# A change to a kernel

A Trainium2 kernel in raw Bass. Each change is traced through the code before it is run; then its result is given, and at the end why.

## The inputs

From the reference program:

~~~python
D_MODEL = 1024
BATCH = 1
SEQ = 256
DEPTH = 2
GRID_W = 64
CTX_LEN = 256
N_MIXERS = 4
BLOCK = 128
WINDOW = 128
WIN_HEADS = 16
WIN_KV = 4
WIN_HD = 64
AX_HEADS = 8
AX_KV = 2
AX_HD = 128
ML_HEADS = 4
ML_DK = 128
ML_DV = 256
ML_CHUNK = 128
D_FF = 2816
ROPE_THETA = 10000.0
EPS = 1e-6
NEG = -1e30
DEPTH_2 = 1
HEAD_DIM = 64
N_NSA_HEADS = 8
N_NSA_KV = 2
NSA_GROUP = N_NSA_HEADS // N_NSA_KV
N_FOX_HEADS = 8
D_NSA = N_NSA_HEADS * HEAD_DIM
D_FOX = N_FOX_HEADS * HEAD_DIM
D_MIX = D_NSA + D_FOX
D_KV = N_NSA_KV * HEAD_DIM
D_PROJ = D_NSA + 6 * D_KV + 3 * N_NSA_HEADS + 3 * D_FOX + N_FOX_HEADS
CMP_BLOCK = 32
CMP_STRIDE = 16
CMP_HIDDEN = 128
SEL_BLOCK = 64
SEL_TOPK = 16
WINDOW_2 = 512
Q_BLOCK = 128
N_EXPERTS = 32
TOP_K = 4
D_FF_2 = D_MODEL
SWIGLU_LIMIT = 7.0
SWIGLU_ALPHA = 1.702
PLE_DIM = 256
NEG_2 = -1e30
FORCED_SCORE = 1e9
_drawn_inputs = setup_inputs
def setup_inputs(seed=0):
    out = dict(first_inputs(seed))
    for name, value in second_inputs(seed + 1).items():
        if name != "x":
            out[name + "_2"] = value
    return out
def setup_inputs(seed=0):
    import zlib
    import numpy as np
    out = dict(_drawn_inputs(seed))
    spreads = {}
    factors = {'win_q_norm': 4.206,
     'win_k_norm': 3.993,
     'win_sink': 8.0,
     'pe_cmp_k_2': 3.532,
     'b_router_2': 3.022,
     'b_up_2': 8.0,
     'b_down_2': 8.0,
     'ln_ple_2': 150.082,
     'ln_f_2': 22.85}
    for name, (base, spread) in spreads.items():
        noise = np.random.default_rng([zlib.crc32(name.encode()), seed]).standard_normal(out[name].shape)
        drawn = base * np.exp(spread * noise) if base else spread * noise
        out[name] = jnp.asarray(drawn.astype(out[name].dtype))
    for name, factor in factors.items():
        out[name] = (out[name] * factor).astype(out[name].dtype)
    return out
~~~

## The kernel

This version passes the check below. Parts that the changes do not touch are left out, as marked.

~~~python
from contextlib import ExitStack
import numpy as np
import concourse.bass as bass
from concourse import mybir
F32 = mybir.dt.float32
F32R = mybir.dt.float32r
I32 = mybir.dt.int32
ALU = mybir.AluOpType
ACT = mybir.ActivationFunctionType
AX_X = mybir.AxisListType.X
P = 128
D = 1024
KC = D // P
T = 256
TT = 2 * T
# ... lines 16 to 20 left out
WIN_HEADS, WIN_KV, HD = 16, 4, 64
# ... lines 22 to 25 left out
CMP_BLOCK, CMP_STRIDE, CMP_HIDDEN = 32, 16, 128
NCMP = (T - CMP_BLOCK) // CMP_STRIDE + 1
BLOCKS = 2 * NCMP + 1
NE, TOP_K = 32, 4
CAP = 64
# ... lines 31 to 35 left out
CELLS = 6
# ... lines 37 to 49 left out
TAB = {}
# ... lines 51 to 53 left out
    TAB[_name] = (_n, _w)
    _n += _w
NTAB = _n
# ... lines 57 to 74 left out
    plan, last, loads, at = {}, [None] * CELLS, [0] * CELLS, 0
# ... lines 76 to 96 left out
        at = (at + items) % CELLS
# ... lines 98 to 103 left out
NORMS = [dict(T=TT, shift=True, ready=None), dict(T=T, shift=True, ready=H_UPDATES["win_out"]),
# ... lines 105 to 120 left out
def build(nc, wdense, wmoe, small_d, tab_d, tab2_d, x_d, ctx_d, p_d, wg_d, wr_d, bup_d, bdown_d, out_d):
    with ExitStack() as stack:
        def sb(name, shape, dt=F32):
            return stack.enter_context(nc.sbuf_tensor(name, shape, dt))
        def sem(name):
            return stack.enter_context(nc.semaphore(name))
        ring = sb("ring", [P, MCELLS * CELL])
        ring_at = nc.sbuf_base - MCELLS * CELL * 4
        hT = sb("hT", [P, KC, TT])
        aT_ = sb("aT", [P, KC * TT])
        aT_at = nc.sbuf_base - KC * TT * 4
        A = sb("A", [P, 11264])
        A_at = nc.sbuf_base - 11264 * 4
        W = sb("W", [P, 3072])
# ... lines 135 to 137 left out
        tab = sb("tab", [P, NTAB])
# ... lines 139 to 147 left out
        ps = stack.enter_context(nc.psum_tensor("ps", [P, 8, 512], F32))
        def vec(name, a=0, b=None):
            o, w = SMALL[name]
            return small[:, o + a:o + (w if b is None else b)]
# ... lines 152 to 154 left out
        ident = table("ident")
# ... lines 156 to 166 left out
        def placed(name, at, size, parts=P):
# ... lines 168 to 193 left out
        def wait(e, s, value):
            if not isinstance(value, int) or value > 0:
                e.wait_ge(s, value)
# ... lines 197 to 227 left out
        def used(name, k, i):
# ... lines 229 to 236 left out
            if name in ("down0", "down1"):
                S = ffs[int(name[-1])]
# ... lines 239 to 248 left out
            if name == "gate":
# ... lines 250 to 253 left out
        q2 = A[:, 0:2048].rearrange("p (c k t) -> p c k t", c=4, k=2)
        kd2 = A[:, 2048:3072].rearrange("p (g k t) -> p g k t", g=2, k=2)
        kf2 = A[:, 3072:4096].rearrange("p (c t) -> p c t", c=4)
        kvc = A[:, 4096:5120].rearrange("p (k g t) -> p k g t", k=2, g=2)
        vsw = A[:, 5120:5632].rearrange("p (s n) -> p s n", s=2)
# ... lines 259 to 274 stand in the diff
            return tab2[:, o + a:o + (w if b is None else b)]
        tab2_in, gw_in, in_proj, in_copied = sem("tab2_in"), sem("gw_in"), sem("in_proj"), sem("in_copied")
# ... lines 277 to 283 stand in the diff
            return ring[:, k * CELL:(k + 2) * CELL].rearrange("p (q k h n) -> p k h q n", q=2, k=4, h=2)
        def down_cells(k):
# ... lines 286 to 327 left out
        wT_out, wT_ready = sem("wT_out"), sem("wT_ready")
        bias_out, bias_ready = sem("bias_out"), sem("bias_ready")
# ... lines 330 to 332 left out
        moe = {k: sem("moe_" + k) for k in MOE_SEMS}
        moe_landed = [sem(f"moe_landed{k}") for k in range(MCELLS)]
        def since(M, name):
            a, b, c = MOE_SEMS[name]
            return (a + PASSES * b + c) * M
# ... lines 338 to 345 stand in the diff
            with e.If(n > 0):
                body()
        def passes(e, M, body):
            if M == main:
                with e.Fori(0, PASSES) as p:
                    body(p, p)
            else:
                with e.Fori(0, LATER) as r:
                    with e.Fori(0, NE) as x:
# ... lines 355 to 362 left out
        def _(sp):
# ... lines 364 to 388 left out
            sp.dma_start(gw[:, 0], wg_d).then_inc(gw_in, 16)
            sp.dma_start(gw[:, 1], wr_d).then_inc(gw_in, 16)
            stream("w_in")
            sp.wait_ge(ffs[1]["down"], KC)
# ... lines 393 to 399 stand in the diff
            sp.dma_start(b_down, bdown_d).then_inc(bias_in, 16)
            sp.dma_start(hT[:, 0:2, T:TT], p_d).then_inc(p_in, 16)
            def load_cell(k, e):
                sp.dma_start(ring[:, k * CELL:(k + 1) * CELL], wmoe[ORDER[k] + e * MCELLS]).then_inc(moe_landed[k], 16)
            def expert_weights():
                for k in range(MCELLS):
                    if k < CELLS:
                        sp.wait_ge(*free(*PLAN["moe"]["first"][k]["before"]))
                    elif k == CELLS:
                        sp.wait_ge(w_out_done, KC)
# ... lines 410 to 436 left out
        def _(pool):
# ... lines 438 to 444 left out
            def ffn(L, Tn):
                S = ffs[L]
                act = ff.rearrange("p (c t) -> p c t", c=FC)
                with pool.Fori(0, 2) as i:
                    for j in range(11):
                        jj = i * 11 + j
                        b = j % 2
                        pool.wait_ge(S["silu"], jj + 1)
# ... lines 453 to 481 stand in the diff
                act.dma_start(small[:], small_d).then_inc(consts_in, 16)
                act.dma_start(tab[:], tab_d).then_inc(consts_in, 16)
                act.wait_ge(consts_in, 32)
                act.wait_ge(conds_ready, 1)
                act.activation(conds[:, :, 2:4], vec("cond").rearrange("p (k s) -> p k s", k=KC), ACT.Silu).then_inc(conds_ready, 1)
            def ada_copy(g):
                act.wait_ge(ada_out, 2 * g + 2)
                wait(act, ada_turned, g)
                act.activation(ada_rows, ps[:, 7, :], ACT.Copy).then_inc(ada_copied, 1)
# ... lines 491 to 504 left out
            def norm(n, src=None, before=lambda: None):
                x = NORMS[n]
                Tn, G = x["T"], x["groups"]
                src = hT if src is None else src
# ... lines 509 to 519 left out
                if x["split"]:
                    layer, which = n // 2, n % 2
                    for c in range(KC):
                        for s in range(Tn // T):
                            act.wait_ge(norm_scaled, x["scaled0"] + c * (Tn // T) + s + 1)
                            cols = slice(s * T, (s + 1) * T)
# ... lines 526 to 550 left out
            def win_attention():
                def exps(c):
                    for b in range(2):
                        st = stats[:, 32 * (c % 2):32 * (c % 2) + 32]
                        act.wait_ge(att_nm, 2 * c + b + 1)
                        for s in range(2):
                            L = winL[c % 2][:, b, s, :]
                            act.activation(L, L, ACT.Exp, bias=st[:, 4 + 2 * b + s:5 + 2 * b + s],
                                           accum_out=st[:, 8 + 2 * b + s:9 + 2 * b + s]).then_inc(att_e, 1)
                        act.activation(st[:, 12 + 2 * b:14 + 2 * b], st[:, 4 + 2 * b:6 + 2 * b], ACT.Exp,
                                       bias=vec("sink", 2 * c + b, 2 * c + b + 1)).then_inc(att_e, 1)
                def copies(c):
                    if c >= 1:
                        act.wait_ge(att_o, c)
                    for b in range(2):
                        for s in range(2):
                            act.wait_ge(att_t, 4 * c + 2 * b + s + 1)
                            act.activation(winPT[b][:, :, s * P:(s + 1) * P], ps[:, 4 + s, :].rearrange("p (k q) -> p k q", k=4),
                                           ACT.Copy).then_inc(att_pt, 1)
                def finish(c):
                    act.wait_ge(att_o, c + 1)
                    act.activation(aL[:, c, :], ps[:, 6, 0:T], ACT.Copy).then_inc(att_out, 1)
# ... lines 573 to 581 left out
            def ffn(L, Tn):
                S = ffs[L]
                bring_in(ACT.Silu, L)
                with act.Fori(0, 2) as i:
                    for j in range(11):
                        jj, b = i * 11 + j, j % 2
                        for s in range(2):
                            act.wait_ge(S["up"], jj * 2 + s + 1)
                            act.wait_ge(S["act"], jj - 1 if j else jj)
                            act.activation(ffn_buf(s, b, Tn), ps[:, 2 * b + s, 0:Tn], ACT.Copy,
                                           scale=conv(L, 1, s)[:, bass.ds(jj, 1)]).then_inc(S["center"], 1)
# ... lines 593 to 610 left out
            def block2_in():
                for f in range(16):
# ... lines 613 to 615 left out
                    src = ps[:, f % 4, 0:T]
# ... lines 617 to 630 left out
            def gates2():
                act.wait_ge(tm_proj, 4)
                act.wait_ge(gate_x, 1)
                act.activation(gates, ps[:, 7, 0:64].rearrange("p (s n) -> p s n", s=2)[:, :, 0:24], ACT.Sigmoid).then_inc(gate_a, 1)
                act.wait_ge(gate_x, 1)
                act.activation(gtmp[:, 16:32], gtmp[:, 0:16], ACT.Abs).then_inc(gate_a, 1)
                act.wait_ge(gate_a, 2)
                act.activation(gtmp[:, 32:48], gtmp[:, 16:32], ACT.Exp, scale=-1.0).then_inc(gate_a, 1)
                act.wait_ge(gate_a, 3)
                act.activation(gtmp[:, 48:64], gtmp[:, 32:48], ACT.Ln, bias=1.0).then_inc(gate_a, 1)
# ... lines 641 to 677 stand in the diff
                    act.activation(xt[:, i // 2, (i % 2) * 512:(i % 2 + 1) * 512], ps[:, 1 + i, :], ACT.Copy).then_inc(x_ready, 1)
            def route():
                act.wait_ge(route_x, ROUTE_EXP)
                for s in range(2):
                    act.activation(ew[:, s, :], lgx[:, s, 0:NE], ACT.Exp, bias=rst[:, s:s + 1]).then_inc(route_e, 1)
# ... lines 683 to 754 left out
        def _(dve):
# ... lines 756 to 841 left out
            def win_attention():
                def scores(c):
                    st = stats[:, 32 * (c % 2):32 * (c % 2) + 32]
                    dve.wait_ge(att_s, c + 1)
                    if c >= 2:
                        dve.wait_ge(att_t, 4 * (c - 1))
                    for b in range(2):
                        dve.memset(st[:, 30:31], 0.0)
                        for s in range(2):
                            dve.tensor_tensor_reduce(winL[c % 2][:, b, s, :], ps[:, 2 * b + s, :], table("band", s * TT, (s + 1) * TT), 1.0, -3e38,
                                                     ALU.add, ALU.max, st[:, 2 * b + s:2 * b + s + 1]).then_inc(att_l, 1)
                        dve.wait_ge(att_l, 4 * c + 2 * b + 2)
                        dve.tensor_scalar(st[:, 4 + 2 * b:6 + 2 * b], st[:, 2 * b:2 * b + 2], vec("sink", 2 * c + b, 2 * c + b + 1), -1.0,
                                          ALU.max, ALU.mult).then_inc(att_nm, 1)
                def sums(c):
                    st = stats[:, 32 * (c % 2):32 * (c % 2) + 32]
                    dve.wait_ge(att_e, 6 * c + 6)
                    dve.tensor_tensor(st[:, 16:20], st[:, 8:12], st[:, 12:16], ALU.add).then_inc(att_inv, 1)
                    dve.wait_ge(att_inv, 2 * c + 1)
                    dve.reciprocal(st[:, 20:24], st[:, 16:20]).then_inc(att_inv, 1)
                    dve.wait_ge(att_inv, 2 * c + 2)
                    for b in range(2):
                        for s in range(2):
                            L = winL[c % 2][:, b, s, :]
                            dve.tensor_scalar(L, L, st[:, 20 + 2 * b + s:21 + 2 * b + s], None, ALU.mult).then_inc(att_p, 1)
# ... lines 867 to 885 left out
            def ffn(L, Tn, after=None):
                S = ffs[L]
# ... lines 888 to 934 left out
            def block2_in():
                def step(ins):
                    ins.then_inc(gate_x, 1)
# ... lines 938 to 943 left out
                for k in range(2):
                    dve.wait_ge(tm_proj, 2 + k)
                    dve.tensor_copy(vf2[:, :, k * T:(k + 1) * T], ps[:, 5 + k, :].rearrange("p (s n) -> p s n", s=2)).then_inc(tm_copied, 1)
# ... lines 947 to 949 left out
                dve.tensor_tensor(as2(0), z, vec("b_fg").unsqueeze(1).broadcast_to([P, 2, 8]), ALU.add).then_inc(gate_x, 1)
                dve.wait_ge(gate_x, 1)
                dve.tensor_scalar(gtmp[:, 64:80], gtmp[:, 0:16], 0.0, None, ALU.min).then_inc(gate_x, 1)
# ... lines 953 to 1025 stand in the diff
                    dve.tensor_tensor(hT[:, n, 0:T], src(n), hT[:, n, 0:T], ALU.add).then_inc(h_updated, 1)
            def route():
                n = [0]
                def step(ins):
                    n[0] += 1
                    ins.then_inc(route_x, 1)
                def own():
                    dve.wait_ge(route_x, n[0])
                step(dve.memset(lgx[:, :, NE:NE + 8], -3e38))
# ... lines 1035 to 1071 left out
            def spill():
                n = [0]
                def step(ins):
                    n[0] += 1
                    ins.then_inc(spill_x, 1)
                def own():
                    dve.wait_ge(spill_x, n[0])
# ... lines 1079 to 1111 left out
            def experts(M):
# ... lines 1113 to 1117 left out
                def one(p, e):
# ... lines 1119 to 1121 left out
                    for s in range(2):
                        ins = dve.tensor_scalar(ohw[:, s, :].rearrange("p (h n) -> p h n", h=2), slot2, where[:, s, bass.ds(p, 1)], wt[:, s, bass.ds(e, 1)],
                                                ALU.is_equal, ALU.mult)
                    ins.then_inc(moe["ohw"], 1)
                    for j in range(2):
                        at = since(M, "glu") + p * 8 + 4 * j
# ... lines 1128 to 1179 left out
            norm(3)
            first_two(3, "up1")
            ffn(1, T, "w_in")
# ... lines 1183 to 1190 stand in the diff
            norm(5, oT2)
            for k in range(2, 4):
                split_item("w_out", k)
# ... lines 1194 to 1209 left out
        def _(pe):
# ... lines 1211 to 1216 left out
            def split_tile(out, name, k, half, a_hi, a_lo, signal, i=0):
                x = NORMS[dict(qkv=0, up0=1, sc_in=2, up1=3, w_in=4, w_out=5, gate=7)[name]]
                n, b, cols = split_count(name, k, i), k % 2, slice(half * P, half * P + P)
# ... lines 1220 to 1316 left out
                def scores(c):
                    g = c // 2
                    if c >= 1:
                        pe.wait_ge(att_l, 4 * c)
                    for s in range(2):
                        for b in range(2):
                            half = slice(64 * b, 64 * b + 64)
                            mm = pe.matmul(ps[:, 2 * b + s, :], qall[half, c, s * P:(s + 1) * P], kd[half, g * TT:(g + 1) * TT],
                                           start=True, stop=True)
                    mm.then_inc(att_s, 1)
                def transposes(c):
                    for b in range(2):
                        for s in range(2):
                            n = 4 * c + 2 * b + s
                            pe.wait_ge(att_p, n + 1)
                            if n >= 2:
                                pe.wait_ge(att_pt, n - 1)
                            for k in range(4):
                                mm = pe.transpose(ps[:, 4 + s, k * P:(k + 1) * P], winL[c % 2][:, b, s, k * P:(k + 1) * P], ident)
                            mm.then_inc(att_t, 1)
                def outputs(c):
                    g = c // 2
                    pe.wait_ge(att_pt, 4 * c + 4)
                    if c >= 1:
                        pe.wait_ge(att_out, c)
                    for k in range(4):
                        for b in range(2):
                            mm = pe.matmul(ps[64 * b:64 * b + 64, 6, 0:T], vall[:, k, g * HD:(g + 1) * HD], winPT[b][:, k, :],
                                           start=(k == 0), stop=(k == 3))
                    mm.then_inc(att_o, 1)
# ... lines 1347 to 1391 left out
            def short_conv():
                for n in range(24):
                    m, kind = n // 3, n % 3
# ... lines 1395 to 1400 left out
            def block2_in():
# ... lines 1402 to 1404 left out
                for item in range(11):
                    if item in (2, 9, 10):
                        bank = {2: 4, 9: 5, 10: 6}[item]
                        split_tokens([ps[:, bank, s * T:(s + 1) * T] for s in range(2)], "w_in", item, aL_hi, aL_lo, tm_proj)
                        continue
                    for half in range(2):
                        if f >= 4:
                            pe.wait_ge(in_copied, copied[f - 4])
# ... lines 1413 to 1417 left out
                                       start=(k == 0), stop=(k == KC - 1))
                mm.then_inc(tm_proj, 1)
# ... lines 1420 to 1501 stand in the diff
                        mm = pe.matmul(ps[:, 0, s * NE:(s + 1) * NE], aL[:, k, s * P:(s + 1) * P], gw[:, 1, k, :],
                                       start=(k == 0), stop=(k == KC - 1))
                mm.then_inc(route_proj, 1)
                for i in range(4):
                    for k in range(4):
                        c = (i % 2) * 4 + k
                        mm = pe.transpose(ps[:, 1 + i, k * P:(k + 1) * P], aL[:, c, (i // 2) * P:(i // 2 + 1) * P], ident)
# ... lines 1509 to 1515 left out
            def turn_weights():
                pe.wait_ge(bias_in, 48)
                for c in range(8):
                    q, h, gl = c // 4, c // 2 % 2, c % 2
                    at = q * 512 + gl * 256 + h * P
# ... lines 1521 to 1532 left out
            def experts(M):
# ... lines 1534 to 1550 left out
                def combine(p):
                    pe.wait_ge(moe["ohT"], since(M, "ohT") + p + 1)
                    pe.wait_ge(moe["y"], since(M, "y") + p + 1)
                    for n in range(4):
                        for h in range(2):
                            rows, f = slice(h * CAP, (h + 1) * CAP), 4 * h + n
# ... lines 1557 to 1602 left out
                    split_tile(ps[:, n % 4, T:TT], "gate", n // 2, n % 2, aL_hi, aL_lo, ple_proj)
# ... lines 1604 to 1638 left out
    tiles = [w[:, a:b].reshape(D, -1, P) for a, b in parts]
    return np.stack(tiles, axis=2).reshape(D, -1)
# ... lines 1641 to 1660 left out
    inv = ROPE_THETA ** (-np.arange(freqs, dtype=np.float32) / np.float32(freqs))
# ... lines 1662 to 1670 left out
    dist = q - np.arange(T)[None, None, :]
    put2("dist", np.where(dist >= 0, -dist, FAR))
    put2("causal", np.where(dist >= 0, 0.0, NEG))
    dist = q - (np.arange(16)[None, None, :] * CMP_STRIDE + CMP_BLOCK - 1)
# ... lines 1675 to 1701 left out
    put("w_cmp2_k", np.tile(i["w_cmp2_k_2"][0], (1, 2)))
# ... lines 1703 to 1725 left out
    tab, tab2 = _tables()
# ... lines 1727 to 1746 left out
~~~

## The check

Each version is built for the chip and then run in the instruction-level simulator with its race detector on. The run must end, and the outputs must be finite and agree with the reference within bounds. A version can fail by a data race, a semaphore race, a deadlock, NaN or inf, wrong values, a read of memory that it has not written, or a refusal by the build. The simulator fills memory that was never written with NaN and refuses most reads of bytes that still belong to an earlier tile. The race detector takes semaphore waits and drains, with what follows from them, as order. Queue order serves between TensorE's matmuls and transposes, except in the row-tile case below; on another engine it does not order a compute instruction's write after an earlier compute instruction's read, whatever the distance. It also counts as data races, when nothing orders them, two engines on one PSUM bank and 32-partition quadrant, reads included; two matmuls from different row tiles of one tiling mode into one bank and quadrant; and two Pool instructions in which different Q7 cores both read or both write the same 16 partitions, the cores being counted from each operand's start partition. A wait on an engine's compute instruction covers its earlier compute instructions. Most reads of SBUF or PSUM bytes last written under another tensor's name are refused, padding included.

## Change 1, to the kernel above

~~~diff
--- before.py
+++ after.py
@@ -259,16 +259,21 @@
         vf2 = A[:, 5632:6656].rearrange("p (s n) -> p s n", s=2)
         tab2 = A[:, 6656:6656 + NTAB2]
         kcd = A[:, 8000:8032].rearrange("p (g c) -> p g c", g=2)
-        vcd = A[0:NCMP, 8032:8160].rearrange("p (g d) -> p g d", g=2)
         hid = A[:, 8160:8224].rearrange("p (k n) -> p k n", k=2)
         hid_rows = A[0:BLOCKS, 10560:10816].rearrange("p (k n) -> p k n", k=2)
         gates = A[:, 8256:8304].rearrange("p (s n) -> p s n", s=2)
         nls = A[:, 8304:8320].rearrange("p (s n) -> p s n", s=2)
         gtmp = A[:, 8320:8448]
         st2 = A[:, 8448:8512]
-        st_rows = [hT[:, :, T:TT], A[:, 8512:8512 + KC * T].rearrange("p (c t) -> p c t", c=KC)]
-        L2 = W[:, 0:2048].rearrange("p (b s k) -> p b s k", b=4, s=2)
-        PT2 = W[:, 2048:3072].rearrange("p (b k) -> p b k", b=2)
+        kind_units = [(c, kind) for c in range(4) for kind in (1, 2, 3)]
+        L2 = [W[:, 1024 * b:1024 * b + 1024].rearrange("p (h s k) -> p h s k", h=2, s=2) for b in range(2)]
+        PT2 = W[:, 2048:3072].rearrange("p (h k) -> p h k", h=2)
+        slopes = [A[:, 8512 + 1024 * b:9536 + 1024 * b].rearrange("p (h n) -> p h n", h=2) for b in range(2)]
+        head_of = A[:, 10816:10824]
+        hid_all = A[:, 10832:10960].rearrange("p (g h k) -> p g h k", g=2, h=4)
+        cmp_bias, cmp_L, cmp_PT = hT[:, 6, T:TT], hT[:, 7, T:TT], hT[:, 5, T:TT]
+        cmp_v = hT[:, 3:5, T:TT]
+        cmp_st = A[:, 10960:11056].rearrange("p (k n) -> p k n", k=6)
         oT2 = aT_[:, 2048:4096].rearrange("p (c t) -> p c t", c=KC)
         def table2(name, a=0, b=None):
             o, w = TAB2[name]
@@ -277,7 +282,8 @@
         tm_proj, tm_copied, gate_x, gate_a = sem("tm_proj"), sem("tm_copied"), sem("gate_x"), sem("gate_a")
         cmp_proj, cmp_act, cmp_turned = sem("cmp_proj"), sem("cmp_act"), sem("cmp_turned")
         cmp_hid, cmp_out, cmp_ready = sem("cmp_hid"), sem("cmp_out"), sem("cmp_ready")
-        b_staged, b_s, b_x, b_l = (sem(n) for n in ("b_staged", "b_s", "b_x", "b_l"))
+        b_s, b_x, b_l, b_slope = (sem(n) for n in ("b_s", "b_x", "b_l", "b_slope"))
+        c_s, c_x, c_e, c_p, c_t, c_pt = (sem(n) for n in ("cmp_s", "cmp_x", "cmp_e", "cmp_p", "cmp_t", "cmp_pt"))
         b_e, b_p, b_t, b_pt, b_o, b_out = (sem(n) for n in ("b_e", "b_p", "b_t", "b_pt", "b_o", "b_out"))
         w_out_done = sem("w_out_done")
         def up_cells(k):
@@ -338,8 +344,6 @@
         main, more = 0, 1
         ple_proj, ple_sig, ple_x = sem("ple_proj"), sem("ple_sig"), sem("ple_x")
         out_done = sem("out_done")
-        def nkeys(u, s):
-            return NCMP if u % 4 == 0 else (s + 1) * P
         def if_more(e, body):
             e.wait_ge(more_ready, 1)
             n = e.value_load(need_more[0:1, 0:1], min_val=0, max_val=1)
@@ -393,7 +397,7 @@
             sp.dma_start(tab2[:], tab2_d).then_inc(tab2_in, 16)
             stream("cmp")
             stream("w_out")
-            sp.wait_ge(b_o, 32)
+            sp.wait_ge(b_o, 12)
             sp.wait_ge(b_out, 8)
             for j in range(2):
                 sp.dma_start(b_raw[j * NE:(j + 1) * NE, :], bup_d[:, j * D:(j + 1) * D]).then_inc(bias_in, 16)
@@ -453,29 +457,19 @@
                         pool.wait_ge(S["shift"], jj * 4 + 4)
                         pool.tensor_tensor(act[:, bass.ds(jj, 1), 0:Tn].rearrange("p o t -> p (o t)"), ffn_buf(2, b, Tn), ffn_buf(1, b, Tn),
                                            ALU.mult).then_inc(S["act"], 1)
-            def stage2():
-                pool.wait_ge(in_copied, 28)
+            def slope_times_distance():
+                pool.wait_ge(tab2_in, 16)
                 for c in range(4):
-                    wait(pool, b_o, 8 * (c - 1))
-                    st, g = st_rows[c % 2], c // 2
-                    copies = [
-                        (st[:, 0:2, :], q2[:, c]), (st[:, 2:4, :], kd2[:, g]), (st[:, 4, :], kf2[:, c, :]),
-                        (st[:, 7, 0:NCMP], kcd[:, g, 0:NCMP]), (st[0:NCMP, 7, 64:128], vcd[:, g, :]),
-                        (st[:, 5:7, 0:64], vsw[:, :, g * HD:(g + 1) * HD]),
-                        (st[:, 5:7, 64:128], vsw[:, :, 128 + g * HD:128 + (g + 1) * HD]),
-                        (st[:, 5:7, 128:256], vf2[:, :, c * P:(c + 1) * P]),
-                        (st[:, 7, 128:132].rearrange("p (s n) -> p s n", s=2), nls[:, :, 2 * c:2 * c + 2]),
-                    ]
-                    for k, (dst, src) in enumerate(copies):
-                        if c == 0 and k == 3:
-                            pool.wait_ge(cmp_ready, 2)
-                            pool.wait_ge(tm_copied, 3)
-                            pool.wait_ge(gate_x, 3)
-                        pool.tensor_copy(dst, src).then_inc(b_staged, 1)
+                    if c >= 2:
+                        pool.wait_ge(b_l, 2 * (3 * (c - 2) + 1) + 2)
+                    for h in range(2):
+                        head = 2 * c + h
+                        pool.tensor_tensor(slopes[c % 2][:, h, :], table2("dist"), table2("slope", head, head + 1).broadcast_to([P, TT]),
+                                           ALU.mult).then_inc(b_slope, 1)
             dup_keys()
             ffn(0, T)
             ffn(1, T)
-            stage2()
+            slope_times_distance()
         @block.scalar
         def _(act):
             def consts():
@@ -641,37 +635,49 @@
             def compress2():
                 for k in range(2):
                     act.wait_ge(cmp_proj, k + 1)
-                    act.activation(hid_rows[:, k, :], ps[0:BLOCKS, k, 0:P], ACT.Gelu_apprx_tanh).then_inc(cmp_act, 1)
-                act.wait_ge(cmp_out, 2)
-                act.activation(kcd[:, :, 0:NCMP], ps[:, 2, 0:32].rearrange("p (g c) -> p g c", g=2)[:, :, 0:NCMP], ACT.Copy).then_inc(cmp_ready, 1)
-                act.activation(vcd, ps[0:NCMP, 3, 0:128].rearrange("p (g d) -> p g d", g=2), ACT.Copy).then_inc(cmp_ready, 1)
+                    act.activation(hid_rows[:, k, :], ps[0:BLOCKS, 4 + k, 0:P], ACT.Gelu_apprx_tanh).then_inc(cmp_act, 1)
+            def compress2_keys():
+                act.wait_ge(cmp_out, 1)
+                act.wait_ge(c_x, 2)
+                act.activation(kcd.rearrange("p g c -> p (g c)")[:, 0:BLOCKS], ps[:, 6, 0:BLOCKS], ACT.Copy).then_inc(cmp_ready, 1)
             def attention2():
-                with act.Fori(0, 2) as i:
-                    def exps(v):
-                        st = st2[:, 16 * (v % 4):16 * (v % 4) + 16]
-                        act.wait_ge(b_l, i * 16 + v + 1)
+                def exps(n):
+                    st = st2[:, 32 * (n % 2):32 * (n % 2) + 32]
+                    for h in range(2):
+                        act.wait_ge(b_l, 2 * n + h + 1)
                         for s in range(2):
-                            Lu = L2[:, v % 4, s, 0:nkeys(v, s)]
-                            act.activation(Lu, Lu, ACT.Exp, bias=st[:, 2 + s:3 + s], accum_out=st[:, 4 + s:5 + s]).then_inc(b_e, 1)
-                    def copies(v):
-                        b = v % 2
-                        act.wait_ge(b_t, i * 16 + v + 1)
-                        act.wait_ge(b_o, i * 16 + max(v - 1, 0))
-                        if v % 4 == 0:
-                            act.activation(PT2[0:NCMP, b, 0:T], ps[0:NCMP, 4 + b, 0:T], ACT.Copy).then_inc(b_pt, 1)
-                        else:
-                            act.activation(PT2[:, b, 0:384], ps[:, 4 + b, 0:384], ACT.Copy).then_inc(b_pt, 1)
-                    for v in range(20):
-                        if v < 16:
-                            exps(v)
-                        if 2 <= v < 18:
-                            copies(v - 2)
-                        if v in (11, 19):
-                            m = v // 8 - 1
-                            act.wait_ge(b_o, i * 16 + 8 * m + 8)
-                            for k in range(2):
-                                act.activation(oT2[:, bass.ds(i * 2 + m + 4 * k, 1), :].rearrange("p o t -> p (o t)"), ps[:, 6 + k, 0:T],
-                                               ACT.Copy).then_inc(b_out, 1)
+                            Lu = L2[n % 2][:, h, s, 0:(s + 1) * P]
+                            act.activation(Lu, Lu, ACT.Exp, bias=st[:, 4 + 2 * h + s:5 + 2 * h + s],
+                                           accum_out=st[:, 8 + 2 * h + s:9 + 2 * h + s]).then_inc(b_e, 1)
+                def copies(n):
+                    wait(act, b_o, n)
+                    for h in range(2):
+                        act.wait_ge(b_t, 2 * n + h + 1)
+                        act.activation(PT2[:, h, 0:384], ps[:, 4 + h, 0:384], ACT.Copy).then_inc(b_pt, 1)
+                def finish(n):
+                    c, kind = kind_units[n]
+                    if kind >= 2:
+                        act.wait_ge(b_o, n + 1)
+                        act.activation(oT2[:, c + 4 * (kind - 2), :], ps[:, 4 + kind, 0:T], ACT.Copy).then_inc(b_out, 1)
+                def cmp_exp():
+                    act.wait_ge(c_x, 9)
+                    act.activation(cmp_L, cmp_L, ACT.Exp).then_inc(c_e, 1)
+                def cmp_copy():
+                    act.wait_ge(c_t, 1)
+                    act.activation(cmp_PT, ps[:, 7, 0:T], ACT.Copy).then_inc(c_pt, 1)
+                exps(0)
+                compress2_keys()
+                for n in range(1, 14):
+                    if n < 12:
+                        exps(n)
+                    if n == 1:
+                        cmp_exp()
+                    if n >= 2:
+                        finish(n - 2)
+                    if n < 13:
+                        copies(n - 1)
+                    if n == 2:
+                        cmp_copy()
             def turn_tokens():
                 for i in range(4):
                     act.wait_ge(x_turned, i + 1)
@@ -953,73 +959,113 @@
                 dve.wait_ge(gate_a, 4)
                 dve.wait_ge(gate_x, 2)
                 dve.tensor_tensor(nls, as2(48), as2(64), ALU.subtract).then_inc(gate_x, 1)
-            def compress2():
-                for k in range(2):
-                    dve.wait_ge(cmp_turned, k + 1)
-                    dve.tensor_copy(hid[:, k, 0:BLOCKS], ps[:, k, T:T + BLOCKS]).then_inc(cmp_hid, 1)
             def attention2():
-                PER = 84
-                with dve.Fori(0, 2) as i:
-                    n = [0]
-                    def step(ins):
-                        n[0] += 1
-                        ins.then_inc(b_x, 1)
-                    def own():
-                        dve.wait_ge(b_x, i * PER + n[0])
-                    def scores(u):
-                        b, kind = u % 4, u % 4
-                        st = st2[:, 16 * b:16 * b + 16]
-                        dve.wait_ge(b_s, i * 16 + u + 1)
-                        dve.wait_ge(b_t, i * 16 + max(u - 3, 0))
-                        slope = table2("slope")[:, bass.ds(i * 4 + u // 4, 1)]
-                        if kind == 3:
-                            dve.memset(st[:, 12:13], 0.0)
+                def step(ins):
+                    n_x[0] += 1
+                    ins.then_inc(c_x, 1)
+                def own():
+                    dve.wait_ge(c_x, n_x[0])
+                n_x, b_n = [0], [0]
+                by_head = cmp_L.rearrange("p (s h k) -> p s h k", s=2, h=8)
+                flat = cmp_L.rearrange("p (n k) -> p n k", k=16)
+                def constants2():
+                    step(dve.memset(hid[:, 1, BLOCKS:BLOCKS + 1], 0.0))
+                    step(dve.memset(kcd[:, 1, 15:16], 0.0))
+                    step(dve.tensor_reduce(head_of, ident.rearrange("p (h k) -> p h k", h=8), AX_X, ALU.add))
+                    dve.wait_ge(tab2_in, 16)
+                    for s in range(2):
+                        step(dve.tensor_tensor(cmp_bias.rearrange("p (s h k) -> p s h k", s=2, h=8)[:, s],
+                                               table2("slope").unsqueeze(2).broadcast_to([P, 8, 16]),
+                                               table2("cmp_dist", 16 * s, 16 * s + 16).unsqueeze(1).broadcast_to([P, 8, 16]), ALU.mult))
+                def hidden():
+                    for k in range(2):
+                        dve.wait_ge(cmp_turned, k + 1)
+                        dve.tensor_copy(hid[:, k, 0:BLOCKS], ps[:, 4 + k, T:T + BLOCKS]).then_inc(cmp_hid, 1)
+                    dve.wait_ge(cmp_hid, 2)
+                    own()
+                    dve.tensor_copy(hid_all, hid[:, 1, :].rearrange("p (g k) -> p g k", g=2).unsqueeze(2).broadcast_to([P, 2, 4, 16])
+                                    ).then_inc(cmp_hid, 1)
+                def cmp_values():
+                    dve.wait_ge(cmp_out, 2)
+                    for a in range(2):
+                        dve.tensor_tensor(cmp_v[:, a, :].rearrange("p (h d) -> p h d", h=4), ps[:, 7, 0:HD].unsqueeze(1).broadcast_to([P, 4, HD]),
+                                          head_of[:, 4 * a:4 * a + 4].unsqueeze(2).broadcast_to([P, 4, HD]), ALU.mult).then_inc(cmp_ready, 1)
+                def cmp_scores():
+                    top = cmp_st[:, 0, :]
+                    dve.wait_ge(c_s, 1)
+                    for b in range(2):
+                        odd = lambda x: x.rearrange("p (n b k) -> p b n k", b=2, k=16)[:, b]
+                        step(dve.tensor_tensor(odd(cmp_L), odd(ps[:, 6 + b, 0:T]), odd(cmp_bias), ALU.add))
+                    own()
+                    step(dve.tensor_reduce(top, flat, AX_X, ALU.max))
+                    own()
+                    step(dve.tensor_tensor(flat, flat, top.unsqueeze(2).broadcast_to([P, 16, 16]), ALU.subtract))
+                    assert n_x[0] == 9
+                def cmp_sums():
+                    den, safe, inv, scale = (cmp_st[:, k, :] for k in (1, 2, 3, 4))
+                    dve.wait_ge(c_e, 1)
+                    for s in range(2):
+                        step(dve.tensor_tensor(by_head[:, s], by_head[:, s],
+                                               table2("cmp_mask", 16 * s, 16 * s + 16).unsqueeze(1).broadcast_to([P, 8, 16]), ALU.mult))
+                    own()
+                    step(dve.tensor_reduce(den, flat, AX_X, ALU.add))
+                    own()
+                    step(dve.tensor_scalar(safe, den, 1e-30, None, ALU.max))
+                    own()
+                    step(dve.reciprocal(inv, safe))
+                    own()
+                    step(dve.tensor_tensor(scale.rearrange("p (s h) -> p s h", s=2), inv.rearrange("p (s h) -> p s h", s=2),
+                                           gates.rearrange("p s (h k) -> p s h k", k=3)[:, :, :, 0], ALU.mult))
+                    own()
+                    dve.tensor_tensor(flat, flat, scale.unsqueeze(2).broadcast_to([P, 16, 16]), ALU.mult).then_inc(c_p, 1)
+                def bstep(ins):
+                    b_n[0] += 1
+                    ins.then_inc(b_x, 1)
+                def bown():
+                    dve.wait_ge(b_x, b_n[0])
+                def scores(n):
+                    c, kind = kind_units[n]
+                    st = st2[:, 32 * (n % 2):32 * (n % 2) + 32]
+                    dve.wait_ge(b_s, n + 1)
+                    wait(dve, b_t, 2 * (n - 1))
+                    if kind == 1:
+                        dve.wait_ge(b_slope, 2 * c + 2)
+                    for h in range(2):
+                        dve.memset(st[:, 30:31], 0.0)
                         for s in range(2):
-                            nk = nkeys(u, s)
-                            y, Lu = ps[:, b, s * T:s * T + nk], L2[:, b, s, 0:nk]
-                            if kind == 3:
-                                step(dve.tensor_tensor_reduce(Lu, y, table2("causal", s * T, s * T + nk), 1.0, -3e38,
-                                                              ALU.add, ALU.max, st[:, s:s + 1]))
-                            else:
-                                name, w = ("cmp_dist", 16) if kind == 0 else ("dist", T)
-                                step(dve.scalar_tensor_tensor(out=Lu, in0=table2(name, s * w, s * w + nk), scalar=slope, in1=y,
-                                                              op0=ALU.mult, op1=ALU.add))
-                        if kind != 3:
-                            own()
-                            for s in range(2):
-                                step(dve.tensor_reduce(st[:, s:s + 1], L2[:, b, s, 0:nkeys(u, s)], AX_X, ALU.max))
-                        own()
-                        dve.tensor_scalar(st[:, 2:4], st[:, 0:2], -1.0, None, ALU.mult).then_inc(b_l, 1)
-                    def sums(u):
-                        b, kind = u % 4, u % 4
-                        st = st2[:, 16 * b:16 * b + 16]
-                        dve.wait_ge(b_e, i * 32 + 2 * u + 2)
-                        den = st[:, 4:6]
-                        if kind == 0:
-                            for s in range(2):
-                                Lu = L2[:, b, s, 0:NCMP]
-                                step(dve.tensor_tensor_reduce(Lu, Lu, table2("cmp_mask", s * 16, s * 16 + NCMP), 1.0, 0.0,
-                                                              ALU.mult, ALU.add, st[:, 6 + s:7 + s]))
-                            own()
-                            step(dve.tensor_scalar(st[:, 10:12], st[:, 6:8], 1e-30, None, ALU.max))
-                            own()
-                            den = st[:, 10:12]
-                        step(dve.reciprocal(st[:, 8:10], den))
-                        own()
+                            nk = (s + 1) * P
+                            bias = table2("causal", s * T, s * T + nk) if kind == 3 else slopes[c % 2][:, h, s * T:s * T + nk]
+                            bstep(dve.tensor_tensor_reduce(L2[n % 2][:, h, s, 0:nk], ps[:, 2 * (n % 2) + h, s * T:s * T + nk], bias, 1.0, -3e38,
+                                                           ALU.add, ALU.max, st[:, 2 * h + s:2 * h + s + 1]))
+                        bown()
+                        dve.tensor_scalar(st[:, 4 + 2 * h:6 + 2 * h], st[:, 2 * h:2 * h + 2], -1.0, None, ALU.mult).then_inc(b_l, 1)
+                def sums(n):
+                    c, kind = kind_units[n]
+                    st = st2[:, 32 * (n % 2):32 * (n % 2) + 32]
+                    dve.wait_ge(b_e, 4 * n + 4)
+                    bstep(dve.reciprocal(st[:, 12:16], st[:, 8:12]))
+                    bown()
+                    scale = st[:, 12:16]
+                    if kind < 3:
+                        scale = st[:, 16:20]
+                        gate = gates.rearrange("p s (c h k) -> p c k h s", c=4, h=2)[:, c, kind]
+                        bstep(dve.tensor_tensor(scale.rearrange("p (h s) -> p h s", h=2), st[:, 12:16].rearrange("p (h s) -> p h s", h=2), gate, ALU.mult))
+                        bown()
+                    for h in range(2):
                         for s in range(2):
-                            Lu = L2[:, b, s, 0:nkeys(u, s)]
-                            inv = st[:, 8 + s:9 + s]
-                            if kind == 3:
-                                dve.tensor_scalar(Lu, Lu, inv, None, ALU.mult).then_inc(b_p, 1)
-                            else:
-                                gate = gates[:, s, bass.ds(i * 12 + 3 * (u // 4) + kind, 1)]
-                                dve.tensor_scalar(Lu, Lu, inv, gate, ALU.mult, ALU.mult).then_inc(b_p, 1)
-                    for u in range(18):
-                        if u >= 2:
-                            sums(u - 2)
-                        if u < 16:
-                            scores(u)
-                    assert n[0] == PER, n
+                            Lu = L2[n % 2][:, h, s, 0:(s + 1) * P]
+                            dve.tensor_scalar(Lu, Lu, scale[:, 2 * h + s:2 * h + s + 1], None, ALU.mult).then_inc(b_p, 1)
+                constants2()
+                scores(0)
+                hidden()
+                cmp_values()
+                cmp_scores()
+                for n in range(1, 13):
+                    if n < 12:
+                        scores(n)
+                    sums(n - 1)
+                    if n == 1:
+                        cmp_sums()
             def plain_residual(signal, src, value=lambda n: n + 1):
                 for n in range(KC):
                     dve.wait_ge(signal, value(n))
@@ -1183,8 +1229,6 @@
             dve.wait_ge(h_updated, H_UPDATES["down1"])
             norm(4)
             block2_in()
-            compress2()
-            dve.wait_ge(tab2_in, 16)
             attention2()
             for k in range(2):
                 split_item("w_out", k)
@@ -1420,82 +1464,102 @@
             def compress2():
                 pe.wait_ge(in_copied, 28)
                 for k in range(2):
+                    pe.wait_ge(tm_copied, k + 1)
                     c = PLAN["cmp"]["first"][k]["cell"]
                     has_landed(pe, "cmp", k)
                     w = ring[:, c * CELL:(c + 1) * CELL].rearrange("p (l n) -> p l n", l=16)
                     pos = vec("pe_k" if k == 0 else "pe_v")
-                    out, kv = ps[0:BLOCKS, k, 0:P], kvc[:, k].rearrange("p g t -> p (g t)")
+                    out, kv = ps[0:BLOCKS, 4 + k, 0:P], kvc[:, k].rearrange("p g t -> p (g t)")
                     for l in range(16):
                         pe.matmul(out, pos[:, l:l + 1].broadcast_to([P, BLOCKS]), w[:, l, :], start=(l == 0), stop=False)
                     for l in range(16):
                         mm = pe.matmul(out, kv[:, 2 * l:2 * l + CMP_STRIDE * (BLOCKS - 1) + 1:CMP_STRIDE], w[:, l, :],
                                        start=False, stop=(l == 15))
                     mm.then_inc(cmp_proj, 1)
+            def compress2_out():
                 for k in range(2):
                     pe.wait_ge(cmp_act, k + 1)
-                    pe.transpose(ps[:, k, T:T + BLOCKS], hid_rows[:, k, :], ident[0:BLOCKS, 0:BLOCKS]).then_inc(cmp_turned, 1)
-                pe.wait_ge(cmp_hid, 2)
-                pe.matmul(ps[:, 2, 0:BLOCKS], vec("w_cmp2_k"), hid[:, 0, 0:BLOCKS], start=True, stop=True).then_inc(cmp_out, 1)
-                for g in range(2):
-                    mm = pe.matmul(ps[0:NCMP, 3, g * HD:(g + 1) * HD], hid[:, 1, g * (NCMP + 1):g * (NCMP + 1) + NCMP], vec("w_cmp2_v"),
-                                   start=True, stop=True)
-                mm.then_inc(cmp_out, 1)
+                    pe.transpose(ps[:, 4 + k, T:T + BLOCKS], hid_rows[:, k, :], ident[0:BLOCKS, 0:BLOCKS]).then_inc(cmp_turned, 1)
+                pe.wait_ge(cmp_hid, 3)
+                pe.wait_ge(tm_copied, 3)
+                pe.matmul(ps[:, 6, 0:BLOCKS], vec("w_cmp2_k"), hid[:, 0, 0:BLOCKS], start=True, stop=True).then_inc(cmp_out, 1)
+                pe.wait_ge(gate_x, 1)
+                pe.wait_ge(gate_a, 1)
+                pe.matmul(ps[:, 7, 0:HD], hid_all.rearrange("p g h k -> p (g h k)"), vec("w_cmp2_v"), start=True, stop=True).then_inc(cmp_out, 1)
             def attention2():
-                pe.wait_ge(cmp_ready, 2)
-                pe.wait_ge(tm_copied, 3)
-                with pe.Fori(0, 2) as i:
-                    def scores(u):
-                        h, kind, b, st = u // 4 % 2, u % 4, u % 4, st_rows[u // 8]
-                        if u % 8 == 0:
-                            pe.wait_ge(b_staged, i * 18 + 9 * (u // 8) + 9)
-                        rows = slice(64 * h, 64 * h + 64)
-                        pe.wait_ge(b_l, i * 16 + max(u - 3, 0))
+                def scores(n):
+                    c, kind = kind_units[n]
+                    wait(pe, b_l, 2 * n - 2)
+                    if kind == 3:
+                        for h in range(2):
+                            for s in range(2):
+                                out = ps[:, 2 * (n % 2) + h, s * T:s * T + (s + 1) * P]
+                                for t in range(s + 1):
+                                    o = TAB["tri"][0]
+                                    pe.matmul(out[:, t * P:], nls[:, t, 2 * c + h:2 * c + h + 1].broadcast_to([P, P]), tab[:, o:o + (s + 1 - t) * P],
+                                              start=(t == 0), stop=False)
+                                rows = slice(64 * h, 64 * h + 64)
+                                mm = pe.matmul(out, q2[rows, c, 1, s * P:(s + 1) * P], kf2[rows, c, 0:(s + 1) * P], start=False, stop=True)
+                    else:
                         for s in range(2):
-                            nk = nkeys(u, s)
-                            q = st[rows, 1 if kind == 3 else 0, s * P:(s + 1) * P]
-                            k = st[rows, 7, 0:NCMP] if kind == 0 else st[rows, 1 + kind, 0:nk]
-                            out = ps[:, b, s * T:s * T + nk]
-                            if kind == 3:
-                                for t in range(s + 1):
-                                    f = st[:, 7, 128 + 2 * t + h:129 + 2 * t + h].broadcast_to([P, P])
-                                    o = TAB["tri"][0]
-                                    pe.matmul(out[:, t * P:nk], f, tab[:, o:o + nk - t * P], start=(t == 0), stop=False)
-                            mm = pe.matmul(out, q, k, start=(kind != 3), stop=True)
-                        mm.then_inc(b_s, 1)
-                    def transposes(u):
-                        b = u % 2
-                        pe.wait_ge(b_p, i * 32 + 2 * u + 2)
-                        pe.wait_ge(b_pt, i * 16 + max(u - 1, 0))
-                        out = ps[:, 4 + b, :]
-                        if u % 4 == 0:
-                            for s in range(2):
-                                mm = pe.transpose(out[0:NCMP, s * P:(s + 1) * P], L2[:, u % 4, s, 0:NCMP], ident)
-                        else:
-                            for dst, s, k in ((0, 0, 0), (1, 1, 0), (2, 1, 1)):
-                                mm = pe.transpose(out[:, dst * P:(dst + 1) * P], L2[:, u % 4, s, k * P:(k + 1) * P], ident)
+                            for h in range(2):
+                                rows = slice(64 * h, 64 * h + 64)
+                                mm = pe.matmul(ps[:, 2 * (n % 2) + h, s * T:s * T + (s + 1) * P], q2[rows, c, 0, s * P:(s + 1) * P],
+                                               kd2[rows, c // 2, kind - 1, 0:(s + 1) * P], start=True, stop=True)
+                    mm.then_inc(b_s, 1)
+                def transposes(n):
+                    for h in range(2):
+                        pe.wait_ge(b_p, 4 * n + 2 * h + 2)
+                        wait(pe, b_pt, 2 * n + h - 1)
+                        for dst, s, k in ((0, 0, 0), (1, 1, 0), (2, 1, 1)):
+                            mm = pe.transpose(ps[:, 4 + h, dst * P:(dst + 1) * P], L2[n % 2][:, h, s, k * P:(k + 1) * P], ident)
                         mm.then_inc(b_t, 1)
-                    def outputs(u):
-                        h, kind, b, st = u // 4 % 2, u % 4, u % 2, st_rows[u // 8]
-                        pe.wait_ge(b_pt, i * 16 + u + 1)
-                        if u % 8 == 0:
-                            pe.wait_ge(b_out, i * 4 + u // 4)
-                        o = ps[64 * h:64 * h + 64, 7 if kind == 3 else 6, 0:T]
-                        if kind == 0:
-                            mm = pe.matmul(o, st[0:NCMP, 7, 64:128], PT2[0:NCMP, b, 0:T], start=True, stop=False)
-                        else:
-                            v = {1: 0, 2: 64, 3: 128 + 64 * h}[kind]
-                            pe.matmul(o[:, P:T], st[:, 6, v:v + HD], PT2[:, b, T:T + P], start=(kind == 3), stop=False,
-                                      skip_group_check=(kind == 3))
-                            mm = pe.matmul(o, st[:, 5, v:v + HD], PT2[:, b, 0:T], start=False, stop=(kind >= 2),
-                                           skip_group_check=(kind == 3))
-                        mm.then_inc(b_o, 1)
-                    for u in range(19):
-                        if u < 16:
-                            scores(u)
-                        if 2 <= u < 18:
-                            transposes(u - 2)
-                        if u >= 3:
-                            outputs(u - 3)
+                def outputs(n):
+                    c, kind = kind_units[n]
+                    bank = 7 if kind == 3 else 6
+                    pe.wait_ge(b_pt, 2 * n + 2)
+                    if kind != 2 and c >= 1:
+                        pe.wait_ge(b_out, 2 * c - 1 + (kind == 3))
+                    if kind == 2:
+                        if c == 0:
+                            pe.wait_ge(c_pt, 1)
+                        pe.matmul(ps[:, bank, 0:T], cmp_v[:, c // 2, (c % 2) * P:(c % 2 + 1) * P], cmp_PT, start=False, stop=False,
+                                  skip_group_check=True)
+                    for t in (1, 0):
+                        cols = slice(P, T) if t else slice(0, T)
+                        pt = slice(T, T + P) if t else slice(0, T)
+                        for h in range(2):
+                            v = vf2[:, t, c * P + 64 * h:c * P + 64 * h + 64] if kind == 3 else \
+                                vsw[:, t, (kind - 1) * P + (c // 2) * HD:(kind - 1) * P + (c // 2) * HD + HD]
+                            mm = pe.matmul(ps[64 * h:64 * h + 64, bank, cols], v, PT2[:, h, pt], start=(kind != 2 and t == 1),
+                                           stop=(kind >= 2 and t == 0), skip_group_check=True)
+                    mm.then_inc(b_o, 1)
+                def cmp_scores():
+                    pe.wait_ge(cmp_ready, 3)
+                    for s in range(2):
+                        for head in range(8):
+                            rows, at = slice(64 * (head % 2), 64 * (head % 2) + 64), (8 * s + head) * 16
+                            mm = pe.matmul(ps[:, 6 + head % 2, at:at + 16], q2[rows, head // 2, 0, s * P:(s + 1) * P], kcd[rows, head // 4, :],
+                                           start=True, stop=True)
+                    mm.then_inc(c_s, 1)
+                def cmp_transposes():
+                    pe.wait_ge(c_p, 1)
+                    for s in range(2):
+                        mm = pe.transpose(ps[:, 7, s * P:(s + 1) * P], cmp_L[:, s * P:(s + 1) * P], ident)
+                    mm.then_inc(c_t, 1)
+                scores(0)
+                compress2_out()
+                cmp_scores()
+                pe.wait_ge(gate_x, 3)
+                for n in range(12):
+                    if n < 11:
+                        scores(n + 1)
+                    if n >= 1:
+                        outputs(n - 1)
+                    transposes(n)
+                    if n == 1:
+                        cmp_transposes()
+                outputs(11)
             def route():
                 for s in range(2):
                     for k in range(KC):
~~~

### Trace

1. The hunks in order.
- Layout: `vcd`, `st_rows` go. `L2` becomes two 1024-wide halves of W, `PT2` W 2048:3072. `slopes` takes A 8512:10560, `head_of` A 10816:10824, `hid_all` 10832:10960, `cmp_st` 10960:11056. `cmp_bias`, `cmp_L`, `cmp_PT`, `cmp_v` lie in hT[:, 6], [7], [5], [3:5], columns T:TT.
- Semaphores: `b_staged` goes; `b_slope` and six `c_*` arrive.
- `nkeys` is removed. SP waits `b_o` 12 instead of 32.
- Pool: `stage2` becomes `slope_times_distance`.
- ScalarE: compress2 moves to banks 4 and 5; attention2 is unrolled.
- VectorE: constants, compressed scores, 12 units. PE: the same units.

2. Layout overlaps. `hid_rows` is 10560:10816, slopes end at 8512+2048 = 10560, and the next three start at 10816, 10832 and 10960, ending at 11056 < 11264. `kcd` is 8000:8032, two groups of 16. `hid` is 8160:8224, two rows of 32. These are disjoint. Whether the omitted ffn still uses A there is bounded by `pool` order: slopes follow Pool's own last `ffn(1, T)`, whose products feed "down1"; VectorE passes `h_updated, H_UPDATES["down1"]` before its writes. Ahead of its first slope writes Pool waits only `tab2_in`, and SP starts the tab2 load after `sp.wait_ge(ffs[1]["down"], KC)`, so PE's reads of act in A are over. That closes the slope writes.

3. hT columns T:TT. `p_d` lands in hT[:, 0:2, T:TT], rows 0 and 1; the new buffers take rows 3 to 7. The old `st_rows[0]` used the whole region. First writes are VectorE's `cmp_bias` after norm(4), which is on T = 256 columns. Layer 1 norms use T only, and earlier context reads precede by far. These rows carry the same tensor name, hT.

4. Compression projection on PE. It now uses banks 4 and 5; item 2 uses bank 4, item 9 bank 5, item 10 bank 6, gates bank 7. `pe.wait_ge(tm_copied, k + 1)`: k=0 needs the bank 4 copy, k=1 bank 5. VectorE copies 5+k after `tm_proj` 2+k, each adding to `tm_copied`; the earlier copy of bank 4 is in omitted lines and makes the total 3. `in_copied` 28 keeps `kvc` ready. Semaphore `tm_copied` is incremented by VectorE only in the printed lines. ScalarE reads out rows 0:31 of bank 4 after `cmp_proj` 1, while PE writes bank 5. That is disjoint. The transpose into bank 4 columns 256:287 follows `cmp_act` 1, and for bank 5 `cmp_act` 2. VectorE reads bank 4 after `cmp_turned` 1 while PE writes bank 5. That closes too.

5. Does PE's scores(0) come before compress2_out with a safe bank? Order is compress2, then attention2: scores(0) writes banks 0 and 1. Previous users there are block2_in feature halves f % 4, copied by ScalarE under `in_copied`; 28 was awaited in compress2. It reads q2, kd2, with kind 1. `in_copied` 28 covers the copies of q2, kd2, kf2, kvc as the old Pool wait did. Matmul outputs s=0 at 0:128 and s=1 at 256:512 in a bank, with `start=True, stop=True`, head h in bank h. The row tiles differ (rows 0:64, 64:128) but the banks differ, so the row-tile rule is met.

6. kind 3 row tiles. The cumulative term is a 128-row matmul of `nls` by `tri`, then a 64-row matmul into the same bank, `start=False`. Is a 128-row tile followed by a 64-row tile two row tiles of one tiling mode? The modes differ, so the rule as the Trainium skill's PSUM page words it ("different row tiles of one tiling mode") does not apply. Within a bank only one h appears. For s=1: t=0 writes out[:,0:256] start; t=1 writes out[:,128:256], width (1+1-1)*128 = 128, start False, adding. The second group's start clears bits of the bank, but s=0 is already complete. Fine.

7. VectorE scores(0) waits `b_s` 1; `b_slope` 2. `tensor_tensor_reduce` reads PSUM plus one SBUF tensor, which is legal. `dist` sliced as `s*T : s*T+nk` of 512 columns matches the slopes width TT. Table "slope" is 8 wide, [P,1] broadcast. `st[:, 30:31]` memsets serve no other columns. WAR: L2[n%2] for n=2 is rewritten after `wait(dve, b_t, 2*(n-1))` = 2, meaning both transposes of unit 0 are done. st for n=2 has columns 0:4 and 4:8; ScalarE's exps(0) read 4:8 and finished before sums(0) via `b_e` 4, on the same VectorE queue. Columns 8:12 are written by exps(2) after `b_l` 5, issued after sums(0)'s reciprocal, which completed by bown(). The `scale` reads at 16:20 or 12:16 by tensor_scalar of sums(0), then reciprocal of sums(2) writes 12:16: same engine WAR needs order. `b_e` 12 comes after exps(2), after scores(2)'s `b_l`, after `b_t` 2, after `b_p` 4. So order holds. slopes[c%2] for c=2, `b_l` wait 2*(1)+2 = 4: units 0 and 1 are kinds 1 and 2 of c=0. c=3: 2*(4)+2 = 10, units 3 and 4. Right.

8. PE `scores(n)`: wait `b_l` 2n-2; for n=2 value 2 means unit 0 has been read. n=11: 20. Transposes n,h: bank 4+h, `b_pt` 2n+h-1. For h=0, n=1: 1, so copy of (0,0) done. h=1: 2. Good. At n=0, banks 4 and 5 were read by VectorE's hid copies, covered by `cmp_hid` 3, awaited in compress2_out.

9. `copies(n)` on ScalarE waits `b_o` n, i.e. outputs(n-1) finished with PT2. Outputs(n) waits `b_pt` 2n+2. ScalarE trips: n=1: exps(1), cmp_exp, copies(0); n=2: exps(2), finish(0) nothing, copies(1), cmp_copy; n=3: exps(3), finish(1), copies(2).

10. Does this deadlock? PE loop: n=0: scores(1), transposes(0) [b_p 2 and 4]. n=1: scores(2) needs `b_l` 2; outputs(0) needs `b_pt` 2; transposes(1) needs `b_p` 8; cmp_transposes needs `c_p` 1. n=2: scores(3) needs `b_l` 4; outputs(1) kind 2, c=0, needs `c_pt` 1. VectorE: scores(1), sums(0), cmp_sums, scores(2) [b_t 2], sums(1). cmp_sums needs `c_e` 1: ScalarE order exps(1), cmp_exp, which needs `c_x` 9, already done. ScalarE n=2: exps(2) needs `b_l` 6, VectorE scores(2) needs `b_s` 3 and `b_t` 2. copies(1) needs `b_o` 1 and `b_t` 4: PE transposes(1) needs sums(1) which needs `b_e` 8. cmp_copy needs `c_t` 1, after transposes(1) on PE. Then outputs(1). ScalarE n=3: exps(3) needs scores(3); VectorE scores(3) waits `b_t` 4, met; finish(1) needs `b_o` 2. No cycle. Final: n=13: finish(11) needs `b_o` 12; copies(11) was at n=12. `exps(0)`, then compress2_keys needs `cmp_out` 1, `c_x` 2.

11. c_x counts: constants: 2 memsets, head_of, two biases = 5; cmp_scores 2 + 1 + 1 = 9, matching the assert. `compress2_keys` waits 2: the kcd column [1,15] is memset first. kcd flat is written 0:31, `BLOCKS` = 31, NCMP = 15; column 15 is the overlapping junk block, column 31 is the memset. Group 1 begins at column 16. Right: the old blocks used offset NCMP+1 for group 1. `hid[:,1,31]` zero likewise, so hid_all has 32 per row, and own() guards the copy with all five steps. The disjoint memset needs no order against ScalarE.

12. hid_all is [P, 2, 4, 16], flattened to 128 keys, (g, h, k) i.e. head*16+k. The matmul's output rows 0:128 are head*16+k values, 64 wide. `head_of` is the sum of ident over k in head, an indicator per row. `cmp_v[:, a, (h d)]` = value times indicator for heads 4a+h. In outputs: cmp_v[:, c//2, (c%2)*128:+128] is heads 2c, 2c+1, giving 128 output partitions. Correct. The junk key (k=15) is masked by `cmp_mask` if its 16th entry is zero: the causal mask at key 15 has end 15*16+31 = 271 > 255, so masked for every query. `cmp_dist` uses np.arange(16), so the column exists. The put line is omitted; the earlier slice to NCMP shows 16-wide tables.

13. Is junk bounded? cmp_L = score + slope*cmp_dist, max over 16 including key 15 or masked ones. How masked entries are valued in cmp_dist is in an omitted line; if `FAR` as in "dist", the maximum stays with visible keys. For g=1 key 15 is a zero score; for g=0 a finite junk. For rows with no visible key exp is at most 1 and the mask zeroes it, den 0, safe 1e-30, result 0. Finite.

14. cmp_scores on PE: banks 6 + head%2, columns (8s+head)*16. Each matmul uses start=True, stop=True; head parity gives the row tile, and each parity its own bank. Prior readers: bank 6 by ScalarE compress2_keys and bank 7 by VectorE cmp_values; `cmp_ready` 3 totals one ScalarE and two VectorE increments, so all three are needed. A wait on a full total is no ambiguous count. Bank 6 before: `tm_copied` 3; bank 7: gates, `gate_x` 1 and `gate_a` 1. Gates is ScalarE's first `gate_a` step, and VectorE's z copy is the first `gate_x`, though ScalarE's gates activation waits `gate_x` 1; both reads of bank 7 are ended, provided the omitted first step is `as2(0)` with z from PSUM, which is printed. `z` reads bank 7 and increments `gate_x` first (n=1, then `wait_ge(gate_x, 1)`).

15. VectorE odd(): `(n b k)` with b=2, k=16 of 256 gives n=8: columns (8s+head)*16 with head parity b. Matches. It reads odd(cmp_bias) after... is cmp_bias ordered? hidden() calls own() at count 5 earlier. cmp_L's write order against cmp_exp: `c_x` 9. by_head read after `c_e`. Gates read in cmp_sums: VectorE needs ScalarE's gates; `dve.wait_ge(gate_a, 4)` in block2_in covers it. 

16. Banks 6 and 7 later. PE cmp_transposes writes bank 7 after `c_p` 1, past VectorE's reads. ScalarE cmp_copy reads bank 7, `c_pt` 1 precedes outputs(1). outputs(0) at n=1 writes bank 6, kind 1, c=0, with no wait on `b_out`: VectorE's cmp_scores read of bank 6 finished? It waits `b_pt` 2, after `b_p` from sums(0), issued on VectorE after cmp_scores with own(); ordered. outputs(2), kind 3, bank 7 follows outputs(1)'s `c_pt` wait. For c≥1: kind 1 waits `b_out` 2c-1: c=1: 1, finish(1) bank 6. Kind 3, c=1: 2, finish(2) bank 7. Correct. `nls` is read at kind 3 after `pe.wait_ge(gate_x, 3)`.

17. Accumulation in bank 6: kind 1, h=0: t=1 start into partitions 0:64, columns 128:256, then h=1 start on partitions 64:128; starts clear quadrants 0-1 and 2-3 separately. t=0 writes 0:256 with no start: 0:128 bits clear, overwrites; 128:256 adds. Kind 2: cmp matmul 128 wide onto all, adding, start False. Column tiles then full then column tiles; row tile is all 128 rows throughout. Bank 7 kind 3 starts at t=1. Good. vsw index: kind 1 at 0:128, kind 2 at 128:256, plus group*64: as before.

18. sums gate layout: `(c h k)` k=3, [:, c, kind] after rearrange "p c k h s" gives [P, h, s]. The old index was 12i+3*(u//4)+kind, i.e. 3*head+kind. Same. Compressed gate index is 0. scale index 2h+s matches. st `8+2h+s` accumulators match.

19. Pool instructions: slopes h=0, h=1 read `dist` and the slope from same start partitions, so each core touches its own 16. Rewrites for c≥2 are ordered by `b_l`, yet Pool WAW against its own earlier write: `b_slope` was awaited by VectorE before the reads. VectorE waits `b_slope` 2c+2; closed.

20. Tail. SP waits `b_o` 12, `b_out` 8, equal to the totals; b_raw writes come after outputs. norm(5) uses oT2, written 8 times. The wait on `b_out` ahead of norm(5) lies in omitted lines; channel c+4*(kind-2) completes in order 0, 4, 1, 5; formerly the two finishes also came 0, 4, 1, 5 (i*2+m+4k). The count semantics are unchanged. aT_ upper half: the oT2 write was also there before.

21. Weighing. No fault was found. Remaining doubt: omitted w_out or norm(5) code that used W or hT rows, and values of the tables. The riskiest new access is PE's reuse of banks 6 and 7, closed by `pe.wait_ge(cmp_ready, 3)` and `pe.wait_ge(c_pt, 1)`. The forecast is a pass.

Verdict before the run: it passes the check (chance of passing: 77 in 100).

### Result

The version passed the check. It also gave the right result on a Trainium2 chip.

## Why change 1 passed

A near version failed with a data race:

~~~text
PsumBankConflict: PSUM bank conflict (core 0): PE WRITE(ps) and the earlier PE WRITE(ps) both use PSUM bank 6, partitions 0-31, and nothing orders them: the earlier instruction is PE instruction #4645 and engine PE is only synchronized with PE instructions through #4644. PSUM collision: two Tensor Engine matmuls from different row tiles (stationary operands at SBUF partitions 0 and 64, tiling mode 64x128) write the same PSUM bank quadrant (partitions 0-127 and 0-127) without ordering. The PE array runs different row tiles of one tiling mode concurrently; on trn2 this is NRT error 1004 (PSUM_COLLISION) at 4 or more fp32 columns per matmul and silently wrong sums at 1-2 columns.
[cut]
~~~

From that version to this one (the hunks that bear on the fault; 3 others are left out):

~~~diff
--- before.py
+++ after.py
@@ -661,5 +661,5 @@
                         act.activation(oT2[:, c + 4 * (kind - 2), :], ps[:, 4 + kind, 0:T], ACT.Copy).then_inc(b_out, 1)
                 def cmp_exp():
-                    act.wait_ge(c_x, 8)
+                    act.wait_ge(c_x, 9)
                     act.activation(cmp_L, cmp_L, ACT.Exp).then_inc(c_e, 1)
                 def cmp_copy():
@@ -994,10 +994,12 @@
                     top = cmp_st[:, 0, :]
                     dve.wait_ge(c_s, 1)
-                    step(dve.tensor_tensor(cmp_L, ps[:, 6, 0:T], cmp_bias, ALU.add))
+                    for b in range(2):
+                        odd = lambda x: x.rearrange("p (n b k) -> p b n k", b=2, k=16)[:, b]
+                        step(dve.tensor_tensor(odd(cmp_L), odd(ps[:, 6 + b, 0:T]), odd(cmp_bias), ALU.add))
                     own()
                     step(dve.tensor_reduce(top, flat, AX_X, ALU.max))
                     own()
                     step(dve.tensor_tensor(flat, flat, top.unsqueeze(2).broadcast_to([P, 16, 16]), ALU.subtract))
-                    assert n_x[0] == 8
+                    assert n_x[0] == 9
                 def cmp_sums():
                     den, safe, inv, scale = (cmp_st[:, k, :] for k in (1, 2, 3, 4))
@@ -1538,5 +1540,5 @@
                         for head in range(8):
                             rows, at = slice(64 * (head % 2), 64 * (head % 2) + 64), (8 * s + head) * 16
-                            mm = pe.matmul(ps[:, 6, at:at + 16], q2[rows, head // 2, 0, s * P:(s + 1) * P], kcd[rows, head // 4, :],
+                            mm = pe.matmul(ps[:, 6 + head % 2, at:at + 16], q2[rows, head // 2, 0, s * P:(s + 1) * P], kcd[rows, head // 4, :],
                                            start=True, stop=True)
                     mm.then_inc(c_s, 1)
~~~

The riskiest place is `cmp_scores`. Its 16 matmuls alternate `rows` between SBUF partitions 0:64 and 64:128, so consecutive ones are different row tiles of one tiling mode, and each writes all 128 output partitions. The rule, given by the message and the Trainium skill's PSUM page, is that two such matmuls must not write one bank and quadrant unordered; TensorE queue order does not serve there.

`ps[:, 6 + head % 2, at:at + 16]` keeps it: even heads write bank 6, odd heads bank 7, so each bank receives one row tile. The near version wrote `ps[:, 6, at:at + 16]` for every head. Its message names bank 6, stationary operands at partitions 0 and 64, mode 64x128 and outputs 0-127; likely the pair is two neighbouring heads of that loop.

The read follows the split: `odd(ps[:, 6 + b, 0:T])` takes the eight 16-column groups of each parity. It is two instructions instead of one, hence `assert n_x[0] == 9` and `act.wait_ge(c_x, 9)`. Bank 7 is free by then through `pe.wait_ge(cmp_ready, 3)`, which includes both VectorE reads of the compressed values.

The trace in hindsight. Step 14 decided it: "each parity its own bank", with step 15 matching the read. Step 11's "hid_all has 32 per row" is false: 32 is the width of its source `hid[:, 1, :]`, and `hid_all` is 128 wide, as steps 2 and 12 have it. Another slip is in step 14: "VectorE's z copy" is an `ALU.add` with `b_fg`. That step also calls the source of `z` both omitted and printed; the add is printed, the definition of `z` is not. Step 3's "earlier context reads precede by far", step 5's earlier users of banks 0 and 1, and steps 12 and 13 on `cmp_mask` and `cmp_dist` rested on left-out lines. The pass, in simulator and on chip, settles step 21's doubts about the left-out w_out and norm(5) code and the table values for these inputs. The recounted semaphore counts hold: `c_x` 9 at the end of `cmp_scores` (`cmp_sums` adds six more), `cmp_ready` 3, `b_o` 12, `b_out` 8.

To carry over. When per-head matmuls of one tiling mode contract over different 64-partition halves and nothing orders them, check that heads of different halves write different PSUM banks or quadrants, and that the reader's column selection and semaphore counts follow the split.
